# Hybrid layer: local attention, Hyena FFT convolution, gated branches, LayerNorm

A Trainium2 kernel in Tile, and a series of changes to it. Each change is traced through the code, then its result is given.

The kernel projects 2048 tokens through `w_in` with a seven-product block scheme whose operands `A11` to `S4` and weights are held as high and low float32r parts. Local attention runs over three block groups per half. Its steps are interleaved with a generator, `fill`, that emits other matmuls between them. The Hyena path is a blocked FFT, `fwd`, `inv_a` and `inv_b`, and `attn_out` is paced through it by `drain` as a second generator of 256 steps. PSUM tiles come from `bank`, which hands out tags of one or two slots, and SBUF tiles share slots by tag within pools. Data dependencies follow the order in which the code is traced, matmuls issued through `mmo` keep that order, and a tile waits for a slot until an earlier tile of its tag has had its last access.

## The inputs

The reference program's inputs, by name, type and shape:

~~~text
x: float32 [1, 2048, 1024]
w_in: float32 [1, 1024, 8704]
rel_bias: float32 [32, 16]
attn_sink: float32 [1, 16]
conv_w: float32 [1, 3, 3072]
conv_b: float32 [1, 3072]
filt_w1: float32 [1, 33, 64]
filt_b1: float32 [1, 64]
filt_w2: float32 [1, 64, 64]
filt_b2: float32 [1, 64]
filt_w3: float32 [1, 64, 64]
filt_b3: float32 [1, 64]
filt_w4: float32 [1, 64, 2048]
filt_freq: float32 [1, 64]
hyena_skip: float32 [1, 1024]
w_branch_attn: float32 [1, 1024, 1024]
w_branch_hyena: float32 [1, 1024, 1024]
w_out: float32 [1, 1024, 1024]
ln_g: float32 [1, 1024]
ln_b: float32 [1, 1024]
~~~

## The kernel

This version passes the check below. Parts that the changes do not touch are left out, as marked.

~~~python
import math
from contextlib import ExitStack
import concourse.bass as bass
import concourse.tile as tile
from concourse import mybir
from concourse._compat import with_exitstack
F32 = mybir.dt.float32
F32R = mybir.dt.float32r
AF = mybir.ActivationFunctionType
ALU = mybir.AluOpType
AX = mybir.AxisListType
P = 128
S = 2048
D = 1024
NH = 16
NKV = 4
HD = 64
KT = 8
NCH = 4
CH = 512
NBLK = 16
T_Q, T_K, T_V, T_AG, T_HY, T_HG, T_BR = 0, 8, 10, 12, 20, 44, 52
FILL_N, FILL_A, FILL_GAP, FILL_B, AY = 10, 0.52, 0.09, 0.31, 6
W_RING = 5
PRE = 2
LAST = (0.98, 0.99)
BR_AT = (range(6, 16, 2), range(0, 16, 2))
PARTS = ((0.5, 0.5, 1.0), (0.5, 0.5, 1.0))
BIGN = ("A11", "A12", "S2", "S1")
XOPS = ("A11", "A12", "S2", "S1", "S3", "A22", "S4")
XOP = dict(M1="A11", M2="A12", M3="S4", M4="A22", M5="S1", M6="S2", M7="S3")
WOP = dict(M1="B11", M2="B21", M3="B22", M4="T4", M5="T1", M6="T2", M7="T3")
TDEF = dict(T1=("B12", "B11"), T2=("B22", "T1"), T3=("B22", "B12"), T4=("B21", "T2"))
ACC = dict(M1=("Y", True), M2=("X", True), M3=("Z", False), M4=("Y", False), M5=("Z", True),
           M6=("Y", False), M7=("Y", False))
ALPHA = 2.0 ** 0.25
LN_EPS = 1e-5
MAGIC = 12582912.0
# ... lines 39 to 42 left out
def hybrid_layer_kernel(ctx: ExitStack, tc: tile.TileContext, a: dict, out: bass.AP):
    nc = tc.nc
    mm = nc.tensor.matmul
    def mmo(*args, **kw):
        tc.keep_in_program_order(nc.tensor.matmul(*args, **kw))
    def split(hi, lo, src, eng=None):
        nc.scalar.copy(out=hi, in_=src)
        return (eng or nc.vector).tensor_tensor(out=lo, in0=src, in1=hi.bitcast(F32), op=ALU.subtract)
    def raw_dma(o, i):
        nc.sync.dma_start(out=o.bitcast(F32), in_=i.bitcast(F32))
    dram = ctx.enter_context(tc.tile_pool(name="dram", bufs=1, space=bass.MemoryType.DRAM))
    const = ctx.enter_context(tc.tile_pool(name="const", bufs=1))
    ps = ctx.enter_context(tc.tile_pool(name="ps", bufs=1, space=bass.MemoryType.PSUM, reuse_waits="tile"))
    banks = dict(y0=1, y1=1, zz=1, a=2, b=2, c=1)
    rota = dict(mm=("y0", "y1", "zz"), f=("a", "a", "c"), o=("a", "b"), t=("zz", "y1"))
    turn = dict(mm=0, f=0, o=0, t=0)
    def bank(k):
        if k in rota:
            turn[k] += 1
            k = rota[k][turn[k] % len(rota[k])]
        return ps.tile([P, CH], F32, name="ps_" + k, bufs=banks[k])
    zth_d = dram.tile([S, D], F32R, name="zth_d")
    ztl_d = dram.tile([S, D], F32R, name="ztl_d")
    xg_d = dram.tile([KT, P, S], F32R, name="xg_d")
    ag_d = dram.tile([KT, P, S], F32, name="ag_d")
    br_d = dram.tile([16, P, S], F32, name="br_d")
    ya_d = dram.tile([KT, P, S], F32R, name="ya_d")
    at_d = dram.tile([KT, P, S], F32, name="at_d")
    kk_d = dram.tile([NKV, P, S], F32R, name="kk_d")
    vv_d = dram.tile([NKV, P, NBLK, P], F32R, name="vv_d")
    zk_d = dram.tile([P, 32, 2, 2, CH], F32R, name="zk_d")
    gc_d = [dram.tile([P, 32, CH], F32R, name=f"gc_d{g}") for g in range(2)]
    s2_d = dram.tile([P, 32, 4, P], F32R, name="s2_d")
    ib_d = dram.tile([P, 2, 2, P], F32R, name="ib_d")
    yc_d = dram.tile([S, D], F32, name="yc_d")
    vec_d = dram.tile([NH, 512], F32, name="vec_d")
    rep_d = dram.tile([NH, P, 512], F32, name="rep_d")
    q_d = dram.tile([KT, P, S], F32R, name="q_d")
    xi_d = {n: dram.tile([P, 4, CH], F32R, name="xi_" + n) for n in XOPS}
    h_d = dram.tile([P, 64, 32], F32, name="h_d")
    ident = const.tile([P, P], F32, name="ident")
    sink = const.tile([P, NH], F32, name="sink")
    def transpose(o, i):
        return nc.tensor.transpose(out=o, in_=i, identity=ident)
    def transpose_o(o, i):
        tc.keep_in_program_order(transpose(o, i))
    def pool(name):
        return tc.tile_pool(name=name, bufs=1, reuse_waits="tile")
# ... lines 91 to 93 left out
    big = ctx.enter_context(tc.tile_pool(name="big", bufs=1, side="right", reuse_waits="tile"))
    def big_tiles(n):
        return tuple(big.tile([P, 4, CH], F32R, name=f"x{n}{p}") for p in "hl")
    def load_big(key, engs, stage):
        wh, wl, tiles = [], [], []
        for n in BIGN:
            tiles.append(big_tiles(n))
            for t, w in zip(tiles[-1], (wh, wl)):
                v = t.rearrange("p (a b) c -> p a (b c)", a=2)
                w += [v[:, 0], v[:, 1]]
        yield wh, wl
        for i, (h, l) in enumerate(tiles):
            for k in range(4):
                r = stage()
                nc.sync.dma_start(out=r, in_=a[key][:, 2 * i + k // 2, k % 2 * CH:k % 2 * CH + CH])
                split(h[:, k], l[:, k], r, engs[k % 2])
                yield
    with p1:
        xpool = fx.enter_context(tc.tile_pool(name="xpool", bufs=1, side="right", reuse_waits="tile"))
        wpool = px.enter_context(tc.tile_pool(name="wpool", bufs=1, side="right", reuse_waits="tile"))
        edge = const.tile([P, 24, 2], F32, name="edge")
        gedge = const.tile([P, KT], F32, name="gedge")
        zedge = const.tile([P, KT], F32, name="zedge")
        cw = const.tile([P, 24, 4], F32, name="cw")
        def consts():
            nc.sync.dma_start(out=cw, in_=a["conv"])
            nc.sync.dma_start(out=ident, in_=a["ident"])
            nc.sync.dma_start(out=sink, in_=a["attn_sink"].partition_broadcast(P))
        xops, xparts = {}, {}
        def x_half():
            return xpool.tile([P, 2, CH], F32R, name="xq", bufs=12)
        def alloc_x():
            for n in XOPS:
                parts = [big_tiles(n)] if n in BIGN else [(x_half(), x_half()) for _ in range(2)]
                xparts[n] = parts
                xops[n] = [[t[i][:, k] for t in parts for k in range(4 // len(parts))] for i in range(2)]
        def w_raw():
            return wpool.tile([P, KT, P], F32, name="w_raw", bufs=3)
        def w_tmp():
            return wpool.tile([P, 4, P], F32, name="w_tmp", bufs=3)
        def load_x(p, c, k, dst):
            nc.sync.dma_start(out=dst, in_=a["xT"][:, 2 * p + c, k::4])
        def sums_x(k, r0, r1, tmp, engs):
            def op(i0, i1, f=ALU.subtract):
                o = tmp()
                nc.vector.tensor_tensor(out=o, in0=i0, in1=i1, op=f)
                return o
            s1 = op(r1[:, 0], r1[:, 1], ALU.add)
            s2 = op(s1, r0[:, 0])
            split_x("S2", k, engs[0], s2)
            split_x("S1", k, engs[1], s1)
            s3 = op(r0[:, 0], r1[:, 0])
            split_x("S3", k, engs[2], s3)
            s4 = op(r0[:, 1], s2)
            split_x("A22", k, engs[3], r1[:, 1])
            split_x("S4", k, engs[4], s4)
        def split_x(n, k, e, src):
            h, l = xops[n]
            split(h[k], l[k], src, e)
        def sums_next(k):
            def tmp():
                return hyp[0].tile([P, CH], F32, name="xs", bufs=7)
            def op(o, i0, i1, f=ALU.subtract):
                nc.vector.tensor_tensor(out=o, in0=i0, in1=i1, op=f)
                return o
            def put(n, t):
                nc.sync.dma_start(out=xi_d[n][:, k].bitcast(F32), in_=t)
# ... lines 161 to 173 left out
        class Unit:
            def __init__(self, t0, t1, dst, done):
                self.t, self.dst, self.done = (t0, t1), dst, done
                self.raw, self.ops, self.tmp = None, {}, {}
            def load(self):
                if self.raw is None:
                    self.raw = [w_raw() for _ in range(2)]
                    for r, t in zip(self.raw, self.t):
                        nc.sync.dma_start(out=r, in_=a["w_in"][t])
            def src(self, n):
                if n[0] == "B":
                    return self.raw[int(n[2]) - 1][:, 4 * int(n[1]) - 4:4 * int(n[1])]
                if n not in self.tmp:
                    i0, i1 = (self.src(x) for x in TDEF[n])
                    self.tmp[n] = w_tmp()
                    w_sum[0].tensor_tensor(out=self.tmp[n], in0=i0, in1=i1, op=ALU.subtract)
                return self.tmp[n]
            def prep(self, m):
                self.load()
                v = self.src(WOP[m])
                h = wpool.tile([P, 4, P], F32R, name="w_h", bufs=W_RING)
                l = wpool.tile([P, 4, P], F32R, name="w_l", bufs=W_RING)
                last_split[:] = [split(h, l, v, nc.gpsimd)]
                self.ops[m] = h, l
# ... lines 198 to 240 left out
        def finish(u, m, o):
            def keep(n):
                u.tmp[n] = wpool.tile([P, CH], F32, name=n)
                nc.scalar.copy(out=u.tmp[n], in_=o)
            def add(ti, c, src, n):
                d = u.dst(ti, c)
                nc.vector.tensor_tensor(out=d, in0=src, in1=u.tmp.pop(n), op=ALU.add)
                u.done(ti, c, d)
# ... lines 249 to 263 left out
        def run(gen):
            for _ in gen:
                pass
        def write_z(tp, q, j):
            zh = hyp[0].tile([P, 4, P], F32R, name="zh", bufs=2)
            zl = hyp[0].tile([P, 4, P], F32R, name="zl", bufs=2)
            split(zh, zl, tp.rearrange("p (i c) -> p i c", i=4))
            for t_, d_ in ((zh, zth_d), (zl, ztl_d)):
                raw_dma(d_[q * CH:(q + 1) * CH, j * P:(j + 1) * P].rearrange("(i p) c -> p i c", p=P), t_)
# ... lines 273 to 275 left out
        def load_s1z(pl):
            s1z = pl.tile([P, 2, P], F32R, name="s1z")
            nc.gpsimd.dma_start(out=s1z, in_=a["c_s1z"])
            return s1z
        def z_pairs(fl, s1z, g, p0):
            gs = slice(g * CH, (g + 1) * CH)
            zt = fl.tile([P, 2, CH], F32R, name="zt", bufs=2)
# ... lines 283 to 286 left out
            for i in range(2):
# ... lines 288 to 290 left out
                zo = fl.tile([P, CH], F32, name="zo", bufs=2)
# ... lines 292 to 295 left out
        def hy_stage(p):
            base = 1024 * p
            with pool(f"hy{p}") as hy:
                hyp[0] = hy
                def raw(i):
                    t = hy.tile([P, 1026], F32, name="u", bufs=2) if i < 2 else \
                        hy.tile([P, 1025], F32, name="cv", bufs=3)
                    return t[:, 0:1024].rearrange("p (a c) -> p a c", a=2)
                def new_u(t):
                    u = hy.tile([P, 1026], F32, name="u", bufs=2)
                    if p == 0:
                        nc.gpsimd.memset(u[:, 0:2], 0.0)
                    else:
                        nc.gpsimd.tensor_copy(out=u[:, 0:2], in_=edge[:, t])
                    return u
                def conv(t, u):
                    y = hy.tile([P, 1025], F32, name="cv", bufs=3)
# ... lines 313 to 323 left out
                def z_unit(j):
                    ts, us, ys, cnt = (8 + j, 16 + j), {}, {}, [0, 0]
                    def dst(ti, c):
                        if ti not in us:
                            us[ti] = new_u(ts[ti])
                        return us[ti][:, 2 + c * CH:2 + c * CH + CH]
                    def done(ti, c, d):
# ... lines 331 to 346 left out
                        if p == 1 and j % 4 == 3:
                            tp = bank("b")
                            transpose(tp[0:4, 0:P], zedge[:, j - 3:j + 1])
                            zh = hy.tile([P, 4, P], F32R, name="zh", bufs=2)[0:4, 0]
                            zl = hy.tile([P, 4, P], F32R, name="zl", bufs=2)[0:4, 0]
# ... lines 352 to 363 left out
                def g_unit(j):
                    us, gs, x0, cnt = {}, {}, {}, [0, 0]
                    def dst(ti, c):
                        if ti == 0:
                            if 0 not in us:
                                us[0] = new_u(j)
                            return us[0][:, 2 + c * CH:2 + c * CH + CH]
                        gs[c] = hy.tile([P, CH], F32, name="gate", bufs=2)
                        return gs[c]
# ... lines 373 to 393 left out
                for j in range(KT):
                    units += [z_unit(j), g_unit(j)]
                g = stream(units, mm)
                if p == 0:
                    alloc_x()
                    units[0].load()
                    next(g)
                    r0 = [raw(i) for i in range(4)]
                    for k in range(4):
                        load_x(0, 0, k, r0[k])
                    for i, n in enumerate(("A11", "A12")):
                        for k in range(4):
                            split_x(n, k, nc.vector, r0[k][:, i])
                    r1 = []
                    for k in range(4):
                        r1.append(raw(4) if k % 2 == 0 else
                                  w_raw().rearrange("p a c -> p (a c)").rearrange("p (a c) -> p a c", a=2))
                        load_x(0, 1, k, r1[k])
                    consts()
                    for k in range(4):
                        sums_x(k, r0[k], r1[k],
                               lambda: hy.tile([P, CH], F32, name="xs", bufs=7),
                               (nc.vector, nc.vector, nc.gpsimd, nc.gpsimd, nc.gpsimd))
                    run(g)
                else:
                    for _ in range(9 * 84):
                        next(g)
                    s1z = load_s1z(hy)
                    for i in range(16):
                        z_pairs(hy, s1z, 0, 2 * i)
                        for _ in range(36):
                            next(g, None)
                    run(g)
        def ev_dst(pl):
            def dst(ti, c):
                return pl.tile([P, CH], F32, name="ev", bufs=2)
            return dst
        def store_unit(pl, t, d_, i, p, func=None):
            def done(ti, c, d):
                if func is not None:
                    nc.scalar.activation(out=d, in_=d, func=func)
                cc = 2 * p + c
                nc.sync.dma_start(out=d_[i + ti, :, cc * CH:(cc + 1) * CH].bitcast(F32), in_=d)
            return Unit(t, t + 1, ev_dst(pl), done)
        def k_unit(pl, p):
            def done(t, c, d):
                cc = 2 * p + c
                for h in range(2):
                    hr = slice(h * 64, h * 64 + 64)
                    ks = pl.tile([P, CH], F32R, name="ks", bufs=2)
                    nc.scalar.mul(out=ks[0:64], in_=d[hr], mul=0.125)
                    nc.vector.scalar_tensor_tensor(out=ks[64:128], in0=d[hr], scalar=0.125,
                                                   in1=ks[0:64].bitcast(F32), op0=ALU.mult, op1=ALU.subtract)
                    raw_dma(kk_d[2 * t + h, :, cc * CH:(cc + 1) * CH], ks)
            return Unit(T_K, T_K + 1, ev_dst(pl), done)
        def v_unit(pl, p):
            def done(t, c, d):
                cc = 2 * p + c
                tp = bank("c")
                for i in range(4):
                    transpose(tp[:, i * P:(i + 1) * P], d[:, i * P:(i + 1) * P])
                vs = pl.tile([P, 2, 4, 2, HD], F32R, name="vs")
                tpv = tp.rearrange("p (i h d) -> p h i d", i=4, h=2)
                for h in range(2):
                    split(vs[:, h, :, 0], vs[:, h, :, 1], tpv[:, h])
                    raw_dma(vv_d[2 * t + h, :, 4 * cc:4 * cc + 4], vs[:, h].rearrange("p i a d -> p i (a d)"))
            return Unit(T_V, T_V + 1, ev_dst(pl), done)
        def ag_units(pl, p, ts=range(0, KT, 2)):
            return [store_unit(pl, T_AG + t, ag_d, t, p, AF.Silu) for t in ts]
        def q_units(pl, p, ts=range(0, KT, 2)):
            return [store_unit(pl, T_Q + t, q_d, t, p) for t in ts]
        def br_units(pl, p, ts=range(0, 16, 2)):
            return [store_unit(pl, T_BR + t, br_d, t, p) for t in ts]
        def filter_mlp(fl):
            Hv = h_d.rearrange("p a b -> p (a b)")
            fv = fl.tile([P, 4], F32, name="fv")
            nc.sync.dma_start(out=fv, in_=a["filt_vec"])
            w1 = fl.tile([66, P], F32, name="w1")
            w2 = fl.tile([P, P], F32, name="w2")
            w3 = fl.tile([P, P], F32, name="w3")
# ... lines 474 to 476 left out
            for c in range(NCH):
                ft = fl.tile([66, CH], F32, name="ft", bufs=2)
                nc.sync.dma_start(out=ft, in_=a["feat"][:, c * CH:(c + 1) * CH])
                cur = ft
                for l, w in enumerate((w1, w2, w3)):
                    o = bank("a")
                    mm(o, w, cur, start=True, stop=True)
                    y = fl.tile([P, CH], F32, name="sy", bufs=2)
                    k = fl.tile([P, CH], F32, name="sk", bufs=2)
# ... lines 486 to 495 left out
                    if l < 2:
                        cur = fl.tile([P, CH], F32, name="sh", bufs=2)
                    else:
                        cur = fl.tile([P, CH], F32, name="H", bufs=2)
                    nc.scalar.activation(out=cur, in_=y, func=AF.Sin)
                nc.sync.dma_start(out=Hv[:, c * CH:(c + 1) * CH], in_=cur)
            rb = fl.tile([32, NH], F32, name="rb")
            nc.sync.dma_start(out=rb, in_=a["rel_bias"])
            oh = fl.tile([32, 512], F32, name="ft", bufs=2)
            nc.sync.dma_start(out=oh, in_=a["onehot"])
            mk = fl.tile([NH, 512], F32, name="sy", bufs=2)
# ... lines 507 to 509 left out
            vec = fl.tile([NH, 512], F32, name="sk", bufs=2)
# ... lines 511 to 514 left out
        def filter_setup(fl, wr):
            dl = fl.tile([P, D], F32, name="dl")
            nc.sync.dma_start(out=dl, in_=a["absdelta"].partition_broadcast(P))
            tn = fl.tile([P, 32], F32, name="tn")
            nc.sync.dma_start(out=tn, in_=a["tneg"])
            w4h = fl.tile([P, D], F32R, name="w4h")
            w4l = fl.tile([P, D], F32R, name="w4l")
            for g in range(2):
                gs = slice(g * CH, (g + 1) * CH)
                w4r = wr.tile([P, CH], F32, name="sy", bufs=2)
                nc.sync.dma_start(out=w4r, in_=a["filt_w4"][:, gs])
                split(w4h[:, gs], w4l[:, gs], w4r)
            s1k = fl.tile([P, 2, P], F32R, name="s1k")
            nc.gpsimd.dma_start(out=s1k, in_=a["c_s1k"])
            return dl, tn, w4h, w4l, s1k
        def filter_quads(fl, cs):
            dl, tn, w4h, w4l, s1k = cs
            def filt_quad(q):
                hs = fl.tile([P, 8, 64], F32, name="hs", bufs=2)
# ... lines 534 to 538 left out
                hh = fl.tile([P, 8, 64], F32R, name="hh")
                hl = fl.tile([P, 8, 64], F32R, name="hl")
                split(hh, hl, hs, nc.gpsimd)
                for i in range(4):
# ... lines 543 to 545 left out
                    for g in range(2):
# ... lines 547 to 551 left out
                        dc = fl.tile([P, CH], F32, name="dc", bufs=3)
                        nc.scalar.activation(out=dc, in_=dl[:, gs], func=AF.Exp, scale=tn[:, pr:pr + 1])
                        nc.vector.tensor_tensor(out=dc, in0=o, in1=dc, op=ALU.mult)
                        if pr == 0:
                            sk = fl.tile([P, CH], F32, name="ko", bufs=3)
                            nc.sync.dma_start(out=sk[0:1], in_=a["hyena_skip"][:, gs])
                            nc.vector.tensor_tensor(out=dc[0:1], in0=dc[0:1], in1=sk[0:1], op=ALU.add)
                        th = fl.tile([P, CH], F32R, name="th", bufs=3)
                        tl = fl.tile([P, CH], F32R, name="tl", bufs=3)
# ... lines 561 to 565 left out
                        ko = fl.tile([P, CH], F32, name="ko", bufs=3)
# ... lines 567 to 570 left out
        def attention(p, at, last=None):
            groups = (((0, 2), (3, 4), (5, 6)), ((7, 9), (10, 12), (13, 15)))[p]
            kvt = {}
            def load_kv(kv):
                kt, vt = [], {}
                for g, (b0, b1) in enumerate(groups):
                    k0, k1 = max(b0 - 1, 0), min(b1 + 1, NBLK - 1)
                    k_ = at.tile([P, (k1 - k0 + 1) * P], F32R, name=f"k{g}")
# ... lines 579 to 582 left out
                    v_ = at.tile([P, v1 - v0 + 1, P], F32R, name=f"v{g}")
# ... lines 584 to 592 left out
            def take(n):
                n = int(n) - taken[0]
                for _ in range(max(n, 0)):
                    next(fill, None)
                    taken[0] += 1
# ... lines 598 to 600 left out
            def setup(i):
                if i >= len(seq):
                    return
                qt, g = seq[i]
                b0, b1 = groups[g]
                W = (b1 - b0 + 1) * P
                tok = slice(b0 * P, b0 * P + W)
                if g == 0:
                    if qt % 2 == 0:
                        load_kv(qt // 2)
                    for h in range(2):
                        bias[2 * qt + h] = at.tile([P, 384], F32, name="bias", bufs=3)
                        nc.sync.dma_start(out=bias[2 * qt + h], in_=skew(rep_d, 2 * qt + h))
                qh = at.tile([P, 2, 384], F32R, name="qh", bufs=2)
                ql = at.tile([P, 2, 384], F32R, name="ql", bufs=2)
                qv = q_d[qt, :, tok].rearrange("(h p) w -> p h w", h=2).bitcast(F32)
                for r in range(2):
                    nc.sync.dma_start(out=ql[r * 64:r * 64 + 64, :, 0:W].bitcast(F32), in_=qv)
                nc.scalar.copy(out=qh[:, :, 0:W], in_=ql[:, :, 0:W].bitcast(F32))
                nc.gpsimd.tensor_tensor(out=ql[:, :, 0:W], in0=ql[:, :, 0:W].bitcast(F32),
                                        in1=qh[:, :, 0:W].bitcast(F32), op=ALU.subtract)
                ag = at.tile([P, 384], F32, name="ag")
                nc.sync.dma_start(out=ag[:, 0:W], in_=ag_d[qt, :, tok])
                gctx[i] = dict(qt=qt, g=g, b0=b0, b1=b1, ag=ag, tok=tok, W=W, q=(qh, ql))
            steps = [(i, n) for i, (qt, g) in enumerate(seq) for n in range(groups[g][0], groups[g][1] + 1)]
            NS = len(steps)
            stages = [None] * NS
            def st_qk(s):
                i, n = steps[s]
                c = gctx[i]
                u = dict(c)
                u["n"] = n
                if n == c["b0"]:
                    c["ya"] = u["ya"] = at.tile([P, 384], F32, name="ya")
                qs = slice((n - c["b0"]) * P, (n - c["b0"] + 1) * P)
                k0, k1 = max(n - 1, 0), min(n + 1, NBLK - 1)
                nk = k1 - k0 + 1
                off = (k0 - n + 1) * P
                W = nk * P
                u["k0"], u["nk"] = k0, nk
                kt, u["vt"] = kvt[c["qt"] // 2]
                kb, ktile = kt[c["g"]]
                qh, ql = c["q"]
                ksl = ktile[:, (k0 - kb) * P:(k1 - kb + 1) * P]
                scs = [bank("a") for h in range(2)]
                for h in range(2):
                    osl = scs[h][:, 0:W]
                    mmo(osl, qh[:, h, qs], ksl, start=True, stop=False)
                    mmo(osl, ql[:, h, qs], ksl, start=False, stop=True)
                prob = []
                for h in range(2):
                    sc = scs[h]
                    pb = at.tile([P, 386], F32, name="pb", bufs=4)
                    rm = at.tile([P, 4], F32, name="rm", bufs=6)
                    head = 2 * c["qt"] + h
                    nc.gpsimd.tensor_copy(out=pb[:, W:W + 1], in_=sink[:, head:head + 1])
                    nc.vector.tensor_tensor_reduce(
                        out=pb[:, 0:W], in0=sc[:, 0:W], in1=bias[head][:, off:off + W],
                        scale=1.0, scalar=-3.0e38, op0=ALU.add, op1=ALU.max, accum_out=rm[:, 0:1])
                    nc.vector.tensor_scalar(
                        out=rm[:, 1:2], in0=rm[:, 0:1], scalar1=sink[:, head:head + 1],
                        scalar2=-1.0, op0=ALU.max, op1=ALU.mult)
                    nc.scalar.activation(
                        out=pb[:, 0:W + 1], in_=pb[:, 0:W + 1], func=AF.Exp,
                        bias=rm[:, 1:2], accum_out=rm[:, 2:3])
                    nc.vector.reciprocal(out=rm[:, 3:4], in_=rm[:, 2:3])
                    if h == 0:
                        nc.vector.tensor_scalar(out=pb[:, 0:W], in0=pb[:, 0:W], scalar1=rm[:, 3:4],
                                                scalar2=None, op0=ALU.mult)
                    else:
                        nc.scalar.mul(out=pb[:, 0:W], in_=pb[:, 0:W], mul=rm[:, 3:4])
                    prob.append(pb)
                u["prob"] = prob
                stages[s] = u
            def st_tr(s):
# ... lines 676 to 678 left out
                for s0 in range(0, nk, 2):
# ... lines 680 to 686 left out
                    ph = at.tile([P, CH if s0 == 0 else 256], F32R, name=f"ph{s0}")
                    pl = at.tile([P, CH if s0 == 0 else 256], F32R, name=f"pl{s0}")
# ... lines 689 to 693 left out
            def st_pv(s):
# ... lines 695 to 710 left out
                tmp = at.tile([64, CH], F32, name="tmp")
                nc.scalar.copy(out=tmp[:, 0:nb * 256], in_=pv[64:128, 0:nb * 256])
                pv4 = pv.rearrange("p (b h q) -> p b h q", b=2, h=2)
                tm4 = tmp.rearrange("p (b h q) -> p b h q", b=2, h=2)
                y0 = (n - slot - b0) * P
                for h in range(2):
                    nc.vector.tensor_tensor(
                        out=ya[h * 64:h * 64 + 64, y0:y0 + nb * P].rearrange("p (b q) -> p b q", b=nb),
                        in0=pv4[0:64, 0:nb, h], in1=tm4[:, 0:nb, h], op=ALU.add)
                if n == b1:
                    W = u["W"]
                    nc.gpsimd.tensor_tensor(out=ya[:, 0:W], in0=ya[:, 0:W], in1=u["ag"][:, 0:W], op=ALU.mult)
                    nc.sync.dma_start(out=ya_d[u["qt"], :, u["tok"]].bitcast(F32), in_=ya[:, 0:W])
            w_sum[0] = nc.gpsimd
            take(84 + 12)
            setup(0)
            take(84 + 48)
            f0 = taken[0]
            for s in range(NS + 2):
                def part(x):
                    take(f0 + (total - f0) * min((s + PARTS[p][x]) / NS, 1.0))
                if s < NS:
                    st_qk(s)
                    i, n = steps[s]
                    if n == gctx[i]["b0"]:
                        setup(i + 1)
                part(0)
                if s == NS and last:
                    last(0)
                if s >= 2:
# ... lines 741 to 744 left out
                part(2)
                if s >= NS and last:
                    last(s - NS + 1)
            run(fill)
# ... lines 749 to 789 left out
        def load_split(pl, src, engs):
            l = pl.tile([P, 2, CH], F32R, name="fl", bufs=4)
            h = pl.tile([P, 2, CH], F32R, name="fh", bufs=4)
            last_ld[:] = [nc.sync.dma_start(out=l.bitcast(F32), in_=src.bitcast(F32))]
            nc.scalar.copy(out=h, in_=l.bitcast(F32))
            for i, e in enumerate(engs):
                e.tensor_tensor(out=l[:, i], in0=l[:, i].bitcast(F32), in1=h[:, i].bitcast(F32),
                                op=ALU.subtract)
            return h, l
        mats = {}
        last_ld = []
        def mat_in(f):
            mats[f] = fa.tile([P, 4, P], F32R, name="mat", bufs=5)
            raw_dma(mats[f], s2_d[:, f])
        def fwd_in(n):
            f, g = divmod(n, 2)
            h, l = x_half(), x_half()
            last_ld[:] = [nc.sync.dma_start(out=l.bitcast(F32), in_=zk_d[:, f, g].bitcast(F32))]
            nc.scalar.copy(out=h, in_=l.bitcast(F32))
            for i in range(2):
                nc.gpsimd.tensor_tensor(out=l[:, i], in0=l[:, i].bitcast(F32), in1=h[:, i].bitcast(F32),
                                        op=ALU.subtract)
            ins[n] = h, l
        def fwd(n, hl):
            f = n // 2
            h, l = hl
            m = mats[f]
            kp, zp = bank("f"), bank("f")
            for i, o in ((1, kp), (0, zp)):
                mmo(o, m[:, 0], h[:, i], start=True, stop=False)
                mmo(o, m[:, 1], h[:, i], start=False, stop=False)
                mmo(o, m[:, 0], l[:, i], start=False, stop=True)
            k = fa.tile([P, CH], F32, name="ka", bufs=2)
            nc.scalar.copy(out=k, in_=kp)
            t1 = bank("t")
            t2 = fa.tile([P, CH], F32, name="t2", bufs=3)
            lo_, hi_ = slice(0, 64), slice(64, 128)
            nc.vector.tensor_tensor(out=t1[lo_], in0=zp[lo_], in1=k[lo_], op=ALU.mult)
            nc.vector.scalar_tensor_tensor(out=t2[lo_], in0=zp[hi_], scalar=-1.0, in1=k[hi_],
                                           op0=ALU.mult, op1=ALU.mult)
            nc.vector.tensor_tensor(out=t1[hi_], in0=zp[lo_], in1=k[hi_], op=ALU.mult)
            nc.vector.tensor_tensor(out=t2[hi_], in0=zp[hi_], in1=k[lo_], op=ALU.mult)
            nc.vector.tensor_tensor(out=t1, in0=t1, in1=t2, op=ALU.add)
            yh = fa.tile([P, CH], F32R, name="yh", bufs=4)
            yl = fa.tile([P, CH], F32R, name="yl", bufs=4)
            split(yh, yl, t1)
            return yh, yl
        def inv_a(n, y):
            f, g = divmod(n, 2)
            yh, yl = y
            m = mats[f]
            o = bank("y0")
            mmo(o, m[:, 2], yh, start=True, stop=False)
            mmo(o, m[:, 3], yh, start=False, stop=False)
            mmo(o, m[:, 2], yl, start=False, stop=True)
            go = ff.tile([P, CH], F32, name="go", bufs=4)
            nc.scalar.copy(out=go, in_=o)
            nc.sync.dma_start(out=gc_d[g][:, f].bitcast(F32), in_=go)
        fa = None
        ff = None
        wa, wg = [], []
        ins, ys = {}, {}
        def enter_fft(i):
            nonlocal fa
            if i == 0:
                px.close()
                fa = fx.enter_context(tc.tile_pool(name="fa", bufs=1, side="right", reuse_waits="tile"))
                mat_in(0)
                for n in range(PRE):
                    fwd_in(n)
                wg[:] = [load_big("w_branch_attn", (nc.gpsimd, nc.gpsimd),
                                  lambda: fa.tile([P, CH], F32, name="ws", bufs=3))]
                wa[:] = next(wg[0])
            else:
                ys[i - 1] = fwd(i - 1, ins.pop(i - 1))
                fft_next(i - 1)
        def fft_next(n):
            f = n // 2
            if n + PRE < 64:
                fwd_in(n + PRE)
            if n % 2 and f + 1 < 32:
                mat_in(f + 1)
        with pool("at1") as at:
            attention(1, at, enter_fft)
    with ExitStack() as p2:
        def load_hyena(pl, fb):
            wh = pl.tile([P, KT, D], F32R, name="b0")
            wl = pl.tile([P, KT, D], F32R, name="b1")
            yield [wh[:, k] for k in range(KT)], [wl[:, k] for k in range(KT)]
            for k in range(KT):
                r = fb.tile([P, D], F32, name="wst", bufs=2)
                nc.sync.dma_start(out=r, in_=a["w_branch_hyena"][:, k])
                for n in range(2):
                    ns = slice(n * CH, (n + 1) * CH)
                    split(wh[:, k, ns], wl[:, k, ns], r[:, ns])
                yield
        def branch(wh, wl, yh, yl, dt_, o):
            ds = slice(dt_ * P, (dt_ + 1) * P)
            for k in range(KT):
                mm(o, wh[k][:, ds], yh[:, k], start=k == 0, stop=False)
                mm(o, wh[k][:, ds], yl[:, k], start=False, stop=False)
                mm(o, wl[k][:, ds], yh[:, k], start=False, stop=k == KT - 1)
        with pool("ff") as ff_:
            ff = ff_
            yc_v = yc_d.rearrange("(n m) c -> m n c", m=64)
            def inv_in(fb, n):
                q, g = divmod(n, 2)
                return load_split(fb, gc_d[g][8 * q:8 * q + 8].rearrange("(h a) f c -> (a f) h c", h=2),
                                  (nc.vector, nc.gpsimd))
            def inv_b(fb, n, hl):
                q, g = divmod(n, 2)
                h, l = hl
                o = bank("f")
                for hf in range(2):
                    mmo(o, ib[:, hf, 0], h[:, hf], start=hf == 0, stop=False)
                    mmo(o, ib[:, hf, 1], h[:, hf], start=False, stop=False)
                    mmo(o, ib[:, hf, 0], l[:, hf], start=False, stop=hf == 1)
                go = ff.tile([P, CH], F32, name="go", bufs=4)
                nc.scalar.copy(out=go, in_=o)
                nc.sync.dma_start(out=yc_v[4 * q:4 * q + 4, :, g * CH:(g + 1) * CH], in_=go)
            def ay_in(c, k):
                yl = ff.tile([P, 2, 256], F32R, name="ayl", bufs=AY)
                yh = ff.tile([P, 2, 256], F32R, name="ayh", bufs=AY)
                nc.sync.dma_start(out=yl.bitcast(F32),
                                  in_=ya_d[k:k + 2, :, c * 256:c * 256 + 256].rearrange("k p c -> p k c").bitcast(F32))
                split(yh, yl, yl.bitcast(F32), nc.gpsimd)
                return yh, yl
            def attn_out():
                nxt = [ay_in(0, k) for k in range(0, KT, 2)]
                for c in range(8):
                    cs = slice(c * 256, c * 256 + 256)
                    ys, nxt = nxt, []
                    for d in range(0, KT, 2):
                        g = ff.tile([P, 2, 256], F32, name="ga", bufs=2)
                        ob = bank("b")
                        for i in range(2):
                            o = ob[:, i * 256:(i + 1) * 256]
                            ds = slice((d + i) * P, (d + i + 1) * P)
                            for kp in range(4):
                                for k in (2 * kp, 2 * kp + 1):
                                    yh, yl = (t[:, k % 2] for t in ys[kp])
                                    mmo(o, wah[k][:, ds], yh, start=k == 0, stop=False)
                                    mmo(o, wah[k][:, ds], yl, start=False, stop=False)
                                    mmo(o, wal[k][:, ds], yh, start=False, stop=k == KT - 1)
                                if i == 1 and kp == 3:
                                    nc.scalar.copy(out=g, in_=ob.rearrange("p (k c) -> p k c", k=2))
                                    nc.sync.dma_start(out=at_d[d:d + 2, :, cs].rearrange("k p c -> p k c"), in_=g)
                                yield
                                if i == 1 and c < 7 and d == KT - 2:
                                    nxt.append(ay_in(c + 1, 2 * kp))
            fill = attn_out()
            drained = [0]
            def drain(frac):
                while drained[0] < frac * 256:
                    next(fill, None)
                    drained[0] += 1
            wah, wal = wa
            ib = ff.tile([P, 2, 2, P], F32R, name="ib")
            raw_dma(ib, ib_d)
            LAG = 3
            for n in range(2, 64 + LAG):
                if n < 64:
                    ys[n] = fwd(n, ins.pop(n))
                    fft_next(n)
                    for _ in range(2):
                        next(wg[0], None)
                    drain((n - FILL_N) * FILL_A / (63 - FILL_N))
                if n >= LAG:
                    inv_a(n - LAG, ys.pop(n - LAG))
                    drain((n - FILL_N + 0.5) * FILL_A / (63 - FILL_N))
            fx.close()
            bigh = ctx.enter_context(tc.tile_pool(name="bigh", bufs=1, side="right", reuse_waits="tile"))
            with pool("fb") as fb:
                ins = {n: inv_in(fb, n) for n in range(3)}
                drain(FILL_A + FILL_GAP)
                wb = load_hyena(bigh, fb)
                wbh, wbl = next(wb)
                for n in range(32):
                    if n % 4 == 3:
# ... lines 969 to 974 left out
            fo0 = ctx.enter_context(tc.tile_pool(name="fo0", bufs=1, side="right", reuse_waits="tile"))
            def prep(c, bk="c", tr=transpose, pause=lambda n: None):
                cs = slice(c * 256, c * 256 + 256)
                yh = fo0.tile([P, KT, 256], F32R, name="yh", bufs=2)
                yl = fo0.tile([P, KT, 256], F32R, name="yl", bufs=2)
                ycs = []
                for n in range(2):
                    ks = slice(n * 4, n * 4 + 4)
                    yc = [ff.tile([P, CH], F32, name="go", bufs=4) if c == 0 and n else
                          fo0.tile([P, CH], F32, name="yc", bufs=3) for i in range(2)]
                    ycs.append(yc)
                    for i in range(2):
                        r0 = c * 256 + i * P
                        nc.sync.dma_start(out=yc[i], in_=yc_d[r0:r0 + P, n * CH:(n + 1) * CH])
                    last_ld[:] = [nc.sync.dma_start(out=yl[:, ks].bitcast(F32),
                                                    in_=xg_d[ks, :, cs].rearrange("k p c -> p k c").bitcast(F32))]
                for n in range(2):
                    pause(n)
                    yc = ycs[n]
                    for kk in range(4):
                        k = n * 4 + kk
                        tp = bank(bk)[:, 0:256]
                        for i in range(2):
                            tr(tp[:, i * P:(i + 1) * P], yc[i][:, kk * P:(kk + 1) * P])
                        y = fo0.tile([P, 256], F32, name="yp", bufs=2)
                        nc.vector.tensor_tensor(out=y, in0=tp, in1=yl[:, k].bitcast(F32), op=ALU.mult)
                        split(yh[:, k], yl[:, k], y)
                return yh, yl
            nxt = prep(0, "mm", transpose_o, lambda n: drain(LAST[n]))
            drain(1.0)
            with tc.issue_after(last_ld[0].ins):
                wo = load_big("w_out", (nc.gpsimd, nc.vector), lambda: fo0.tile([P, CH], F32, name="yc", bufs=3))
                woh, wol = next(wo)
                for _ in wo:
                    pass
        with pool("fo") as fo:
            lng = fo.tile([P, D], F32, name="lng")
            lnb = fo.tile([P, D], F32, name="lnb")
            nc.sync.dma_start(out=lng, in_=a["ln_g"].partition_broadcast(P))
            nc.sync.dma_start(out=lnb, in_=a["ln_b"].partition_broadcast(P))
            eps = fo.tile([P, 1], F32, name="eps")
            nc.vector.memset(eps, LN_EPS)
            br_v = br_d.rearrange("(t d) p s -> p d t s", t=2)
            for c in range(8):
                cs = slice(c * 256, c * 256 + 256)
                yh, yl = nxt
                if c < 7:
                    nxt = prep(c + 1)
                mh = fo.tile([P, KT, 256], F32R, name="mh")
                ml = fo.tile([P, KT, 256], F32R, name="ml")
                for d in range(KT):
                    o = bank("mm")[:, 0:256]
                    branch(wbh, wbl, yh, yl, d, o)
                    g = fo.tile([P, 2, 256], F32, name="ga", bufs=2)
                    nc.sync.dma_start(out=g, in_=br_v[:, d, :, cs])
                    ar = fo.tile([P, 256], F32, name="ar", bufs=2)
# ... lines 1031 to 1036 left out
                for i in range(2):
                    ts = slice(i * P, (i + 1) * P)
                    row = c * 256 + i * P
                    xr = fo.tile([P, D], F32, name="xr", bufs=2)
                    nc.sync.dma_start(out=xr, in_=a["x"][row:row + P])
                    st = fo.tile([P, 2, 6], F32, name="st", bufs=2)
                    mv = fo.tile([P, 2], F32, name="mv", bufs=2)
                    sd = fo.tile([P, 1], F32, name="sd", bufs=2)
# ... lines 1045 to 1065 left out
def skew(rep, h):
    v = rep[h]
    return bass.AP(tensor=v.tensor, offset=v.offset + 127, ap=[[511, P], [1, 384]])
def _round_r(v):
    import numpy as np
    b = np.ascontiguousarray(v, np.float32).view(np.uint32).astype(np.uint64)
    b = (b + 0x7FF + ((b >> 12) & 1)) & 0xFFFFF000
    return b.astype(np.uint32).view(np.float32)
def _pair(m):
    import numpy as np
    hi = _round_r(m.astype(np.float32))
    lo = _round_r((m - hi.astype(np.float64)).astype(np.float32))
    return hi, lo
def _t5_bucket(rel):
    import numpy as np
    half, max_exact = 16, 8
    ret = (rel > 0).astype(np.int32) * half
    n = np.abs(rel)
    n_safe = np.maximum(n, 1).astype(np.float32)
    large = max_exact + (np.log(n_safe / max_exact) / math.log(128 / max_exact)
                         * (half - max_exact)).astype(np.int32)
    large = np.minimum(large, half - 1)
    return (ret + np.where(n < max_exact, n, large)).astype(np.int32)
# ... lines 1089 to 1179 left out
    def bd(w):
        w = np.asarray(w)[0]
        o = np.zeros((2 * w.shape[0], P), w.dtype)
        o[:w.shape[0], :64] = w
        o[w.shape[0]:, 64:] = w
        return o
# ... lines 1186 to 1197 left out
def kernel(**inputs):
# ... lines 1199 to 1203 left out
    for name, v in arrays.items():
        feeds[f"in_{name}_dram"] = v
        aps[name] = nc.dram_tensor(f"in_{name}_dram", v.shape, mybir.dt.from_np(v.dtype),
                                   kind="ExternalInput").ap()
    out = nc.dram_tensor("out_0_dram", (S, D), F32, kind="ExternalOutput").ap()
# ... lines 1209 to 1213 left out
~~~

## The check

Each version is built for the chip and then run in the instruction-level simulator with its race detector on. The run must end, and the outputs must be finite and agree with the reference within bounds. A version can fail by a data race (a PSUM bank conflict among them), a semaphore race, a deadlock, NaN or inf, wrong values, a read of memory that it has not written, or a refusal by the build. The simulator fills memory that was never written with NaN and refuses most reads of bytes that still belong to an earlier tile. Tile gives a tile its slot at its first write; tiles of one tag take their slots in the order in which the code first writes them, while other ready work may be reordered; a deadlock over slots is found when the kernel is built.

## Change 1, to the kernel above

~~~diff
--- before.py
+++ after.py
@@ -133,20 +133,23 @@
             return wpool.tile([P, 4, P], F32, name="w_tmp", bufs=3)
         def load_x(p, c, k, dst):
             nc.sync.dma_start(out=dst, in_=a["xT"][:, 2 * p + c, k::4])
-        def sums_x(k, r0, r1, tmp, engs):
-            def op(i0, i1, f=ALU.subtract):
-                o = tmp()
+        def sums_x(r0, r1, tmp):
+            v, g = nc.vector, nc.gpsimd
+            def op(o, i0, i1, f=ALU.subtract):
                 nc.vector.tensor_tensor(out=o, in0=i0, in1=i1, op=f)
                 return o
-            s1 = op(r1[:, 0], r1[:, 1], ALU.add)
-            s2 = op(s1, r0[:, 0])
-            split_x("S2", k, engs[0], s2)
-            split_x("S1", k, engs[1], s1)
-            s3 = op(r0[:, 0], r1[:, 0])
-            split_x("S3", k, engs[2], s3)
-            s4 = op(r0[:, 1], s2)
-            split_x("A22", k, engs[3], r1[:, 1])
-            split_x("S4", k, engs[4], s4)
+            s2 = []
+            for k in range(4):
+                s1 = op(tmp(), r1[k][0], r1[k][1], ALU.add)
+                s2.append(op(tmp(), s1, r0[k][:, 0]))
+                split_x("S2", k, v, s2[k])
+                split_x("S1", k, v, s1)
+            for k in range(4):
+                split_x("S3", k, v, op(r1[k][0], r0[k][:, 0], r1[k][0]))
+            for k in range(4):
+                split_x("A22", k, (v, g)[k % 2], r1[k][1])
+            for k in range(4):
+                split_x("S4", k, (v, g)[k % 2], op(s2[k], r0[k][:, 1], s2[k]))
         def split_x(n, k, e, src):
             h, l = xops[n]
             split(h[k], l[k], src, e)
@@ -406,14 +409,21 @@
                             split_x(n, k, nc.vector, r0[k][:, i])
                     r1 = []
                     for k in range(4):
-                        r1.append(raw(4) if k % 2 == 0 else
-                                  w_raw().rearrange("p a c -> p (a c)").rearrange("p (a c) -> p a c", a=2))
-                        load_x(0, 1, k, r1[k])
+                        if k < 2:
+                            r = raw(4) if k == 0 else \
+                                w_raw().rearrange("p a c -> p (a c)").rearrange("p (a c) -> p a c", a=2)
+                            load_x(0, 1, k, r)
+                            r1.append([r[:, 0], r[:, 1]])
+                            continue
+                        if k == 2:
+                            r1.append([hy.tile([P, CH], F32, name="gate", bufs=2) for _ in range(2)])
+                        else:
+                            r1.append([hy.tile([P, 4, P], F32R, name=n, bufs=2).bitcast(F32).rearrange(
+                                "p i c -> p (i c)") for n in ("zh", "zl")])
+                        for h in range(2):
+                            nc.sync.dma_start(out=r1[k][h], in_=a["xT"][:, 1, k + 4 * h])
                     consts()
-                    for k in range(4):
-                        sums_x(k, r0[k], r1[k],
-                               lambda: hy.tile([P, CH], F32, name="xs", bufs=7),
-                               (nc.vector, nc.vector, nc.gpsimd, nc.gpsimd, nc.gpsimd))
+                    sums_x(r0, r1, lambda: hy.tile([P, CH], F32, name="xs", bufs=7))
                     run(g)
                 else:
                     for _ in range(9 * 84):
@@ -616,15 +626,26 @@
                 qv = q_d[qt, :, tok].rearrange("(h p) w -> p h w", h=2).bitcast(F32)
                 for r in range(2):
                     nc.sync.dma_start(out=ql[r * 64:r * 64 + 64, :, 0:W].bitcast(F32), in_=qv)
-                nc.scalar.copy(out=qh[:, :, 0:W], in_=ql[:, :, 0:W].bitcast(F32))
-                nc.gpsimd.tensor_tensor(out=ql[:, :, 0:W], in0=ql[:, :, 0:W].bitcast(F32),
-                                        in1=qh[:, :, 0:W].bitcast(F32), op=ALU.subtract)
                 ag = at.tile([P, 384], F32, name="ag")
                 nc.sync.dma_start(out=ag[:, 0:W], in_=ag_d[qt, :, tok])
                 gctx[i] = dict(qt=qt, g=g, b0=b0, b1=b1, ag=ag, tok=tok, W=W, q=(qh, ql))
+            def q_split(i, after=None):
+                if i >= len(seq):
+                    return
+                (qh, ql), W = gctx[i]["q"], gctx[i]["W"]
+                def ops():
+                    nc.scalar.copy(out=qh[:, :, 0:W], in_=ql[:, :, 0:W].bitcast(F32))
+                    nc.gpsimd.tensor_tensor(out=ql[:, :, 0:W], in0=ql[:, :, 0:W].bitcast(F32),
+                                            in1=qh[:, :, 0:W].bitcast(F32), op=ALU.subtract)
+                if after is None:
+                    ops()
+                else:
+                    with tc.issue_after(after.ins):
+                        ops()
             steps = [(i, n) for i, (qt, g) in enumerate(seq) for n in range(groups[g][0], groups[g][1] + 1)]
             NS = len(steps)
             stages = [None] * NS
+            last_exp = [None]
             def st_qk(s):
                 i, n = steps[s]
                 c = gctx[i]
@@ -660,7 +681,7 @@
                     nc.vector.tensor_scalar(
                         out=rm[:, 1:2], in0=rm[:, 0:1], scalar1=sink[:, head:head + 1],
                         scalar2=-1.0, op0=ALU.max, op1=ALU.mult)
-                    nc.scalar.activation(
+                    last_exp[0] = nc.scalar.activation(
                         out=pb[:, 0:W + 1], in_=pb[:, 0:W + 1], func=AF.Exp,
                         bias=rm[:, 1:2], accum_out=rm[:, 2:3])
                     nc.vector.reciprocal(out=rm[:, 3:4], in_=rm[:, 2:3])
@@ -725,6 +746,7 @@
             take(84 + 12)
             setup(0)
             take(84 + 48)
+            q_split(0)
             f0 = taken[0]
             for s in range(NS + 2):
                 def part(x):
@@ -734,6 +756,8 @@
                     i, n = steps[s]
                     if n == gctx[i]["b0"]:
                         setup(i + 1)
+                    elif n == gctx[i]["b0"] + 1:
+                        q_split(i + 1, last_exp[0])
                 part(0)
                 if s == NS and last:
                     last(0)
~~~

`sums_x` now works in passes over all four `k`, two `r1` entries load into `gate`, `zh` and `zl` tiles, and the query split moves from `setup` into `q_split`. Two things are to be checked: whether the borrowed tiles and the seven `xs` slots are freed without a circular wait, and whether `q_split` writes each group's `qh` and `ql` before `st_qk` reads them.

`r0` takes both `u` slots and two of three `cv` slots; `r1[0]` takes the third `cv`, and `r1[1]` the third `w_raw` beside the two of `units[0].load()`. `r1[2]` takes both `gate` slots, `r1[3]` one of two `zh` and one of two `zl`, so every load has a slot at once. The first pass makes eight `xs` tiles on seven slots. The eighth, `s2[3]`, can take the slot of `s1` for `k = 0`, freed by its own `s2` and `S1` split. Later passes make no `xs` tile, and `S3`, `A22` and `S4` need 3 × 2 × 2 = 12 `xq` tiles on twelve slots. No pass waits for a matmul, so the next `gate`, `zh` and `u` tiles can take these slots once the splits and passes have read them.

`q_split(0)` stands before the loop. Groups have 3, 2, 2 or 3, 3, 3 blocks, so each reaches `b0 + 1`, where `q_split(i + 1, last_exp[0])` follows the `setup(i + 1)` of `b0` and precedes the next group's first `st_qk`. Its edge points back to an `Exp` already traced, which needs group `i`'s queries and not those of group `i + 1`.

Verdict: it passes the check.

Result: the version passed the check.

## Change 2, to the kernel above

~~~diff
--- before.py
+++ after.py
@@ -107,7 +107,10 @@
                 r = stage()
                 nc.sync.dma_start(out=r, in_=a[key][:, 2 * i + k // 2, k % 2 * CH:k % 2 * CH + CH])
                 split(h[:, k], l[:, k], r, engs[k % 2])
-                yield
+            for t, w in ((h, wh), (l, wl)):
+                v = t.rearrange("p (a b) c -> p a (b c)", a=2)
+                w += [v[:, 0], v[:, 1]]
+        return wh, wl
     with p1:
         xpool = fx.enter_context(tc.tile_pool(name="xpool", bufs=1, side="right", reuse_waits="tile"))
         wpool = px.enter_context(tc.tile_pool(name="wpool", bufs=1, side="right", reuse_waits="tile"))
@@ -806,9 +809,8 @@
             h, l = x_half(), x_half()
             last_ld[:] = [nc.sync.dma_start(out=l.bitcast(F32), in_=zk_d[:, f, g].bitcast(F32))]
             nc.scalar.copy(out=h, in_=l.bitcast(F32))
-            for i in range(2):
-                nc.gpsimd.tensor_tensor(out=l[:, i], in0=l[:, i].bitcast(F32), in1=h[:, i].bitcast(F32),
-                                        op=ALU.subtract)
+            for i, e in enumerate((nc.gpsimd if f % 2 else nc.vector, nc.gpsimd)):
+                e.tensor_tensor(out=l[:, i], in0=l[:, i].bitcast(F32), in1=h[:, i].bitcast(F32), op=ALU.subtract)
             ins[n] = h, l
         def fwd(n, hl):
             f = n // 2
~~~

The change drops the per-chunk `yield` in `load_big`, appends the tile views again with a closing `return`, and splits the low-part subtraction in `fwd_in` between two engines. Two things are to be checked: whether the remaining `yield wh, wl` gives both callers correctly indexed, fully written weights, and whether both halves of `l` are subtracted after the copy to `h` and before `fwd` reads them.

`load_big` still contains `yield wh, wl`, so it stays a generator. Its first `next` builds four tile pairs and eight views per list and hands both lists out. The next resumption, `next(wg[0], None)` at `n = 2`, runs all 4 × 4 = 16 chunks in one go, appends eight repeated views to each list and ends; later calls get `None`. `attn_out` indexes `wah[k]` only for `k < KT = 8`, the original views. Its first step comes at `n = 10`, where 0.5 × 0.52 / 53 × 256 = 1.26; before that the argument of `drain` is zero or negative. All chunks are therefore traced earlier. The three `ws` slots are freed by each chunk's own `split`. For `w_out`, `for _ in wo` runs the generator to its end before `branch` code follows.

In `fwd_in`, the DMA fills `l`, `nc.scalar.copy` reads all of it into `h`, and `l[:, 0]` and `l[:, 1]` are each subtracted once, on VectorE or GpSimd. Both read `h` and overwrite what the copy read, so both wait for it. The matmuls in `fwd` read both halves and are traced afterwards.

Verdict: it passes the check.

Result: the version passed the check.

## Change 3, to the kernel above

~~~diff
--- before.py
+++ after.py
@@ -616,15 +616,26 @@
                 qv = q_d[qt, :, tok].rearrange("(h p) w -> p h w", h=2).bitcast(F32)
                 for r in range(2):
                     nc.sync.dma_start(out=ql[r * 64:r * 64 + 64, :, 0:W].bitcast(F32), in_=qv)
-                nc.scalar.copy(out=qh[:, :, 0:W], in_=ql[:, :, 0:W].bitcast(F32))
-                nc.gpsimd.tensor_tensor(out=ql[:, :, 0:W], in0=ql[:, :, 0:W].bitcast(F32),
-                                        in1=qh[:, :, 0:W].bitcast(F32), op=ALU.subtract)
                 ag = at.tile([P, 384], F32, name="ag")
                 nc.sync.dma_start(out=ag[:, 0:W], in_=ag_d[qt, :, tok])
                 gctx[i] = dict(qt=qt, g=g, b0=b0, b1=b1, ag=ag, tok=tok, W=W, q=(qh, ql))
+            def q_split(i, after=None):
+                if i >= len(seq):
+                    return
+                (qh, ql), W = gctx[i]["q"], gctx[i]["W"]
+                def ops():
+                    nc.scalar.copy(out=qh[:, :, 0:W], in_=ql[:, :, 0:W].bitcast(F32))
+                    nc.gpsimd.tensor_tensor(out=ql[:, :, 0:W], in0=ql[:, :, 0:W].bitcast(F32),
+                                            in1=qh[:, :, 0:W].bitcast(F32), op=ALU.subtract)
+                if after is None:
+                    ops()
+                else:
+                    with tc.issue_after(after.ins):
+                        ops()
             steps = [(i, n) for i, (qt, g) in enumerate(seq) for n in range(groups[g][0], groups[g][1] + 1)]
             NS = len(steps)
             stages = [None] * NS
+            last_exp = [None]
             def st_qk(s):
                 i, n = steps[s]
                 c = gctx[i]
@@ -660,7 +671,7 @@
                     nc.vector.tensor_scalar(
                         out=rm[:, 1:2], in0=rm[:, 0:1], scalar1=sink[:, head:head + 1],
                         scalar2=-1.0, op0=ALU.max, op1=ALU.mult)
-                    nc.scalar.activation(
+                    last_exp[0] = nc.scalar.activation(
                         out=pb[:, 0:W + 1], in_=pb[:, 0:W + 1], func=AF.Exp,
                         bias=rm[:, 1:2], accum_out=rm[:, 2:3])
                     nc.vector.reciprocal(out=rm[:, 3:4], in_=rm[:, 2:3])
@@ -725,6 +736,7 @@
             take(84 + 12)
             setup(0)
             take(84 + 48)
+            q_split(0)
             f0 = taken[0]
             for s in range(NS + 2):
                 def part(x):
@@ -734,6 +746,8 @@
                     i, n = steps[s]
                     if n == gctx[i]["b0"]:
                         setup(i + 1)
+                    elif n == gctx[i]["b0"] + 1:
+                        q_split(i + 1, last_exp[0])
                 part(0)
                 if s == NS and last:
                     last(0)
~~~

The change moves the copy to `qh` and the subtraction into `ql` out of `setup` into `q_split`, which runs one block later behind `last_exp`. Two things are to be checked: whether every group reaches `q_split` before its first `st_qk` reads `qh` and `ql`, and whether the `issue_after` edge forms no cycle with the two-slot `qh` and `ql` tags.

`setup(0)` and then `q_split(0)` run before the loop, so group 0 is split before `st_qk(0)`. Inside the loop `setup(i + 1)` is called at `n == b0` and stores `gctx[i + 1]`; `q_split(i + 1, last_exp[0])` is called at `b0 + 1`. The groups hold 3, 2 and 2 blocks for `p = 0` and 3 each for `p = 1`, so every group has a block `b0 + 1`. The next group's first `st_qk` comes after `b1`, which is at least `b0 + 1`. Past the last group both functions return at `i >= len(seq)`.

The edge of `issue_after` binds only instructions on the engine of `last_exp`, so it binds the copy to `qh`; the GpSimd subtraction follows by its data. The edge points to the `Exp` just traced in group `i`, which depends on group `i`'s `qh` and `ql`. With two slots per tag, the tiles of group `i + 1` take those of group `i - 1`, whose last matmuls were traced in its block `b1`. Each of these waits thus points backwards in the trace, and neither that `Exp` nor those matmuls wait for `q_split(i + 1)`.

Verdict: it passes the check.

Result: the version passed the check.

## Change 4, on top of change 2

~~~diff
--- before.py
+++ after.py
@@ -20,7 +20,7 @@
 CH = 512
 NBLK = 16
 T_Q, T_K, T_V, T_AG, T_HY, T_HG, T_BR = 0, 8, 10, 12, 20, 44, 52
-FILL_N, FILL_A, FILL_GAP, FILL_B, AY = 10, 0.52, 0.09, 0.31, 6
+FILL_N, FILL_A, FILL_GAP, FILL_B, AY = 5, 0.55, 0.09, 0.28, 6
 W_RING = 5
 PRE = 2
 LAST = (0.98, 0.99)
@@ -54,8 +54,8 @@
     const = ctx.enter_context(tc.tile_pool(name="const", bufs=1))
     ps = ctx.enter_context(tc.tile_pool(name="ps", bufs=1, space=bass.MemoryType.PSUM, reuse_waits="tile"))
     banks = dict(y0=1, y1=1, zz=1, a=2, b=2, c=1)
-    rota = dict(mm=("y0", "y1", "zz"), f=("a", "a", "c"), o=("a", "b"), t=("zz", "y1"))
-    turn = dict(mm=0, f=0, o=0, t=0)
+    rota = dict(mm=("y0", "y1", "zz"), f=("a", "a", "c"), o=("a", "b"))
+    turn = dict(mm=0, f=0, o=0)
     def bank(k):
         if k in rota:
             turn[k] += 1
@@ -95,14 +95,9 @@
     def big_tiles(n):
         return tuple(big.tile([P, 4, CH], F32R, name=f"x{n}{p}") for p in "hl")
     def load_big(key, engs, stage):
-        wh, wl, tiles = [], [], []
-        for n in BIGN:
-            tiles.append(big_tiles(n))
-            for t, w in zip(tiles[-1], (wh, wl)):
-                v = t.rearrange("p (a b) c -> p a (b c)", a=2)
-                w += [v[:, 0], v[:, 1]]
-        yield wh, wl
-        for i, (h, l) in enumerate(tiles):
+        wh, wl = [], []
+        for i, n in enumerate(BIGN):
+            h, l = big_tiles(n)
             for k in range(4):
                 r = stage()
                 nc.sync.dma_start(out=r, in_=a[key][:, 2 * i + k // 2, k % 2 * CH:k % 2 * CH + CH])
@@ -823,7 +818,7 @@
                 mmo(o, m[:, 0], l[:, i], start=False, stop=True)
             k = fa.tile([P, CH], F32, name="ka", bufs=2)
             nc.scalar.copy(out=k, in_=kp)
-            t1 = bank("t")
+            t1 = fa.tile([P, CH], F32, name="t1", bufs=3)
             t2 = fa.tile([P, CH], F32, name="t2", bufs=3)
             lo_, hi_ = slice(0, 64), slice(64, 128)
             nc.vector.tensor_tensor(out=t1[lo_], in0=zp[lo_], in1=k[lo_], op=ALU.mult)
@@ -831,7 +826,7 @@
                                            op0=ALU.mult, op1=ALU.mult)
             nc.vector.tensor_tensor(out=t1[hi_], in0=zp[lo_], in1=k[hi_], op=ALU.mult)
             nc.vector.tensor_tensor(out=t2[hi_], in0=zp[hi_], in1=k[lo_], op=ALU.mult)
-            nc.vector.tensor_tensor(out=t1, in0=t1, in1=t2, op=ALU.add)
+            nc.gpsimd.tensor_tensor(out=t1, in0=t1, in1=t2, op=ALU.add)
             yh = fa.tile([P, CH], F32R, name="yh", bufs=4)
             yl = fa.tile([P, CH], F32R, name="yl", bufs=4)
             split(yh, yl, t1)
@@ -840,7 +835,7 @@
             f, g = divmod(n, 2)
             yh, yl = y
             m = mats[f]
-            o = bank("y0")
+            o = bank("b")
             mmo(o, m[:, 2], yh, start=True, stop=False)
             mmo(o, m[:, 3], yh, start=False, stop=False)
             mmo(o, m[:, 2], yl, start=False, stop=True)
@@ -849,7 +844,7 @@
             nc.sync.dma_start(out=gc_d[g][:, f].bitcast(F32), in_=go)
         fa = None
         ff = None
-        wa, wg = [], []
+        wa = []
         ins, ys = {}, {}
         def enter_fft(i):
             nonlocal fa
@@ -859,9 +854,11 @@
                 mat_in(0)
                 for n in range(PRE):
                     fwd_in(n)
-                wg[:] = [load_big("w_branch_attn", (nc.gpsimd, nc.gpsimd),
-                                  lambda: fa.tile([P, CH], F32, name="ws", bufs=3))]
-                wa[:] = next(wg[0])
+                nst = [0]
+                def stage():
+                    nst[0] += 1
+                    return fa.tile([P, CH], F32, name=("t1", "t2")[nst[0] % 2], bufs=3)
+                wa[:] = load_big("w_branch_attn", (nc.vector, nc.gpsimd), stage)
             else:
                 ys[i - 1] = fwd(i - 1, ins.pop(i - 1))
                 fft_next(i - 1)
@@ -901,7 +898,7 @@
             def inv_b(fb, n, hl):
                 q, g = divmod(n, 2)
                 h, l = hl
-                o = bank("f")
+                o = bank("a")
                 for hf in range(2):
                     mmo(o, ib[:, hf, 0], h[:, hf], start=hf == 0, stop=False)
                     mmo(o, ib[:, hf, 1], h[:, hf], start=False, stop=False)
@@ -953,8 +950,6 @@
                 if n < 64:
                     ys[n] = fwd(n, ins.pop(n))
                     fft_next(n)
-                    for _ in range(2):
-                        next(wg[0], None)
                     drain((n - FILL_N) * FILL_A / (63 - FILL_N))
                 if n >= LAG:
                     inv_a(n - LAG, ys.pop(n - LAG))
@@ -1002,13 +997,10 @@
                         nc.vector.tensor_tensor(out=y, in0=tp, in1=yl[:, k].bitcast(F32), op=ALU.mult)
                         split(yh[:, k], yl[:, k], y)
                 return yh, yl
-            nxt = prep(0, "mm", transpose_o, lambda n: drain(LAST[n]))
+            nxt = prep(0, "b", transpose_o, lambda n: drain(LAST[n]))
             drain(1.0)
             with tc.issue_after(last_ld[0].ins):
-                wo = load_big("w_out", (nc.gpsimd, nc.vector), lambda: fo0.tile([P, CH], F32, name="yc", bufs=3))
-                woh, wol = next(wo)
-                for _ in wo:
-                    pass
+                woh, wol = load_big("w_out", (nc.gpsimd, nc.vector), lambda: fo0.tile([P, CH], F32, name="yc", bufs=3))
         with pool("fo") as fo:
             lng = fo.tile([P, D], F32, name="lng")
             lnb = fo.tile([P, D], F32, name="lnb")
~~~

The change makes `load_big` a plain function staged through `t1` and `t2`, moves `t1` to SBUF, reassigns PSUM banks and retunes the fill. Two things are to be checked: whether the two `b` slots can serve `attn_out`, `inv_a` and `prep` without a circular wait, and whether `big` tiles loaded in `enter_fft` are free of earlier readers and written before `attn_out` reads them.

`attn_out` opens one `ob = bank("b")` at a time and keeps it for eight steps, until the copy to `g`. `inv_a` takes a `b` tile, issues three matmuls and frees it by the copy to `go`, so its tiles pass through the other slot without needing `ob`. In `prep(0, "b", ...)`, `drain(0.98)` reaches step 251 = 31 × 8 + 3, so one `ob` is open; each `tp` is freed by the multiply into `y`, again through the second slot. `t1` now lies in SBUF, where the GpSimd add may reach it; the Trainium skill's page on PSUM gives GpSimd no access there. Three `t1` slots replace three `ws` slots of the same size in `fa`.

`enter_fft(0)` is called after `part(0)` at `s == NS`, where the fraction is 1.0 and `take(total)` has advanced `fill`. A new `big` tile's first write waits for the last reader of the old one, and those readers wait for no staging tile. All 16 chunks are traced in that call, each stage slot freed by its `split`. `attn_out` takes its first step at `n = 5`, so every matmul on `wah` follows its writer.

Verdict: it passes the check.

Result: the version passed the check.

## Change 5, on top of change 4

~~~diff
--- before.py
+++ after.py
@@ -920,22 +920,22 @@
                     ys, nxt = nxt, []
                     for d in range(0, KT, 2):
                         g = ff.tile([P, 2, 256], F32, name="ga", bufs=2)
-                        ob = bank("b")
-                        for i in range(2):
-                            o = ob[:, i * 256:(i + 1) * 256]
-                            ds = slice((d + i) * P, (d + i + 1) * P)
-                            for kp in range(4):
+                        os = [bank("mm")[:, 0:256] for _ in range(2)]
+                        for kp in range(4):
+                            for i, o in enumerate(os):
+                                ds = slice((d + i) * P, (d + i + 1) * P)
                                 for k in (2 * kp, 2 * kp + 1):
                                     yh, yl = (t[:, k % 2] for t in ys[kp])
                                     mmo(o, wah[k][:, ds], yh, start=k == 0, stop=False)
                                     mmo(o, wah[k][:, ds], yl, start=False, stop=False)
                                     mmo(o, wal[k][:, ds], yh, start=False, stop=k == KT - 1)
-                                if i == 1 and kp == 3:
-                                    nc.scalar.copy(out=g, in_=ob.rearrange("p (k c) -> p k c", k=2))
-                                    nc.sync.dma_start(out=at_d[d:d + 2, :, cs].rearrange("k p c -> p k c"), in_=g)
+                                if kp == 3:
+                                    nc.any.tensor_copy(out=g[:, i], in_=o)
+                                    if i == 1:
+                                        nc.sync.dma_start(out=at_d[d:d + 2, :, cs].rearrange("k p c -> p k c"), in_=g)
                                 yield
-                                if i == 1 and c < 7 and d == KT - 2:
-                                    nxt.append(ay_in(c + 1, 2 * kp))
+                            if c < 7 and d == KT - 2:
+                                nxt.append(ay_in(c + 1, 2 * kp))
             fill = attn_out()
             drained = [0]
             def drain(frac):
~~~

The change gives each of the two outputs in `attn_out` its own `bank("mm")`, interleaves them inside the `kp` loop and evacuates each with `nc.any.tensor_copy`. Two things are to be checked: whether `y0`, `y1` and `zz` are each copied out before a later group needs that bank, and whether the `ay_in` prefetch fits the six `ayl` and `ayh` slots as `ys[kp]` is released.

Each group of `attn_out` calls `bank("mm")` twice, and the rotation has three one-slot banks. Numbering them 0, 1, 2, consecutive groups take 1 and 2, then 0 and 1, then 2 and 0. A bank is reused only by a later group, and each output is copied to `g[:, i]` at `kp == 3` of its own group, before the next group's first matmul is traced. In the version it starts from, `fwd` uses `f`, `inv_a` and `prep(0, ...)` use `b`, and `inv_b` uses `a`, so none of these asks for `y0`, `y1` or `zz`. The two open sums lie in different banks; the Trainium skill's page on PSUM says a starting matmul clears only its own bank's written-bits, so interleaving loses nothing.

The steps remain 8 × 4 × 4 × 2 = 256. At `d == KT - 2`, `ay_in(c + 1, 2 * kp)` follows both outputs' reads of `ys[kp]`, the last ones. Four tiles are live, prefetches for `kp` 0 and 1 take slots five and six, and those for `kp` 2 and 3 take the slots of `ys[0]` and `ys[1]`, whose matmuls precede them.

Verdict: it passes the check.

Result: the version passed the check.

## Change 6, on top of change 1

~~~diff
--- before.py
+++ after.py
@@ -140,14 +140,14 @@
                 return o
             s2 = []
             for k in range(4):
-                s1 = op(tmp(), r1[k][0], r1[k][1], ALU.add)
+                s1 = op(tmp(), r1[k][:, 0], r1[k][:, 1], ALU.add)
                 s2.append(op(tmp(), s1, r0[k][:, 0]))
                 split_x("S2", k, v, s2[k])
                 split_x("S1", k, v, s1)
             for k in range(4):
-                split_x("S3", k, v, op(r1[k][0], r0[k][:, 0], r1[k][0]))
+                split_x("S3", k, v, op(r1[k][:, 0], r0[k][:, 0], r1[k][:, 0]))
             for k in range(4):
-                split_x("A22", k, (v, g)[k % 2], r1[k][1])
+                split_x("A22", k, (v, g)[k % 2], r1[k][:, 1])
             for k in range(4):
                 split_x("S4", k, (v, g)[k % 2], op(s2[k], r0[k][:, 1], s2[k]))
         def split_x(n, k, e, src):
@@ -409,19 +409,9 @@
                             split_x(n, k, nc.vector, r0[k][:, i])
                     r1 = []
                     for k in range(4):
-                        if k < 2:
-                            r = raw(4) if k == 0 else \
-                                w_raw().rearrange("p a c -> p (a c)").rearrange("p (a c) -> p a c", a=2)
-                            load_x(0, 1, k, r)
-                            r1.append([r[:, 0], r[:, 1]])
-                            continue
-                        if k == 2:
-                            r1.append([hy.tile([P, CH], F32, name="gate", bufs=2) for _ in range(2)])
-                        else:
-                            r1.append([hy.tile([P, 4, P], F32R, name=n, bufs=2).bitcast(F32).rearrange(
-                                "p i c -> p (i c)") for n in ("zh", "zl")])
-                        for h in range(2):
-                            nc.sync.dma_start(out=r1[k][h], in_=a["xT"][:, 1, k + 4 * h])
+                        r1.append(raw(4) if k % 2 == 0 else
+                                  w_raw().rearrange("p a c -> p (a c)").rearrange("p (a c) -> p a c", a=2))
+                        load_x(0, 1, k, r1[k])
                     consts()
                     sums_x(r0, r1, lambda: hy.tile([P, CH], F32, name="xs", bufs=7))
                     run(g)
~~~

The change returns all `r1` entries to whole `cv` and `w_raw` tiles loaded by `load_x`, while `sums_x` keeps its passes over `k`. Two things are to be checked: whether a `cv` slot for `r1[2]` can be freed by work that does not itself wait on `r1[2]`, and whether the `w_raw` slot for `r1[3]` can likewise be freed without a circular wait.

`cv` has three slots: `raw(2)` and `raw(3)` give `r0[2]` and `r0[3]`, and `r1[0]` takes the third. `r1[2]` is the fourth tile. `r0[2]` is still needed by `s2` for `k = 2`, whose `s1` reads `r1[2]`. `r0[3]` is needed by `s2` for `k = 3`; its `s1` is the seventh `xs` tile and is first written after the fifth, the `s1` that reads `r1[2]`. `r1[0]` is needed by the `A22` split of `k = 0`, which first writes an `xq` tile. In code order the `xq` tiles of `S3` come first, and the second pair is first written at `k = 2` from `r1[2]`. So `r1[2]` waits for a slot, and all three holders wait for `r1[2]`.

`w_raw` also has three slots, taken by the two of `units[0].load()` and by `r1[1]`; `r1[3]` is the fourth. `r1[1]` is held by the `A22` split of `k = 1`, into the same blocked `xq` pair. A slot given up by unit 0's weights would load `r1[3]`, but its `s1` still stands behind that of `r1[2]`. The circle stays closed.

Verdict: it deadlocks.

Result: the version deadlocked.

~~~text
DeadlockException: Deadlock detected!
Tile cv_179 (needed by I-180, InstDMACopy from kernel.py::135) is waiting for a slot of tag 'cv' (without tag= or offset=, a tile's tag is its name) of pool 'hy0' (bufs=3); all of that tag's slots are held by cv_153, cv_154, cv_175.
Tile w_raw_271 (needed by I-273, InstDMACopy from kernel.py::185) is waiting for a slot of tag 'w_raw' (without tag= or offset=, a tile's tag is its name) of pool 'wpool' (bufs=3); all of that tag's slots are held by w_raw_128, w_raw_177, w_raw_181.
Tile u_466 (needed by I-467, InstMemset from kernel.py::310) is waiting for a slot of tag 'u' (without tag= or offset=, a tile's tag is its name) of pool 'hy0' (bufs=2); all of that tag's slots are held by u_288, u_346.
[cut]
~~~
